# A change to a kernel

A Trainium2 kernel in Tile. Each change is traced through the code before it is run; then its result is given, and at the end why.

## The inputs

From the reference program:

~~~python
D_MODEL = 1024
BATCH = 1
SEQ = 256
DEPTH = 4
CHUNK = 64
N_MIXERS = 3
NORM_EPS = 1e-6
N_SUBLAYER_NORMS = 6
HG_EXPAND = 128
HG_HEADS = D_MODEL // HG_EXPAND
HG_F_DIM = HG_HEADS * HG_EXPAND
HG_V_DIM = D_MODEL // HG_HEADS
HG_BLOCK = 16
HG_MID = HG_BLOCK // 2
DA_HEAD_DIM = 64
DA_HEADS = D_MODEL // (2 * DA_HEAD_DIM)
DA_Q_BLOCK = 128
POOL_WINDOWS = (2, 4, 8, 16)
POOL_GROUPS = len(POOL_WINDOWS)
POOL_GROUP_DIM = D_MODEL // POOL_GROUPS
D_FF = 2816
N_A = (DEPTH + 2) // 3
N_B = (DEPTH + 1) // 3
N_C = DEPTH // 3
kernel_name = "hybrid_hgrn2_diffattn_pool_macaron"
_drawn_inputs = setup_inputs
def setup_inputs(seed: int = 0) -> dict:
    key = jax.random.key(seed)
    ks = jax.random.split(key, 18)
    f32 = jnp.float32
    def dense(k, shape, fan_in):
        return jax.random.normal(k, shape, f32) * fan_in ** -0.5
    def gain(k, shape, s=0.05):
        return 1.0 + s * jax.random.normal(k, shape, f32)
    G, C = POOL_GROUPS, POOL_GROUP_DIM
    return {
        "x": jax.random.normal(ks[0], (BATCH, SEQ, D_MODEL), f32),
        "norm_gains": gain(ks[1], (DEPTH, N_SUBLAYER_NORMS, D_MODEL)),
        "ffn1_w_in": dense(ks[2], (DEPTH, D_MODEL, 2 * D_FF), D_MODEL),
        "ffn1_w_out": dense(ks[3], (DEPTH, D_FF, D_MODEL), D_FF),
        "ffn2_w_in": dense(ks[4], (DEPTH, D_MODEL, 2 * D_FF), D_MODEL),
        "ffn2_w_out": dense(ks[5], (DEPTH, D_FF, D_MODEL), D_FF),
        "hgrn_w_in": dense(ks[6], (N_A, D_MODEL, 2 * HG_F_DIM + 2 * D_MODEL), D_MODEL),
        "hgrn_gnorm": gain(ks[7], (N_A, HG_V_DIM)),
        "hgrn_w_out": dense(ks[8], (N_A, D_MODEL, D_MODEL), D_MODEL),
        "hgrn_lb_raw": 0.5 * jax.random.normal(ks[9], (DEPTH, HG_F_DIM), f32),
        "diff_w_in": dense(ks[10], (N_B, D_MODEL, 3 * D_MODEL), D_MODEL),
        "diff_lambda": 0.1 * jax.random.normal(ks[11], (N_B, 4, DA_HEAD_DIM), f32),
        "diff_subln": gain(ks[12], (N_B, 2 * DA_HEAD_DIM)),
        "diff_w_out": dense(ks[13], (N_B, D_MODEL, D_MODEL), D_MODEL),
        "pool_w_in": dense(ks[14], (N_C, D_MODEL, D_MODEL), D_MODEL),
        "pool_w_group": dense(ks[15], (N_C, G, C, C), C),
        "pool_scale": gain(ks[16], (N_C, D_MODEL), 0.1),
        "pool_w_out": dense(ks[17], (N_C, D_MODEL, D_MODEL), D_MODEL),
    }
def setup_inputs(seed=0):
    import zlib
    import numpy as np
    out = dict(_drawn_inputs(seed))
    spreads = {}
    factors = {}
    for name, (base, spread) in spreads.items():
        noise = np.random.default_rng([zlib.crc32(name.encode()), seed]).standard_normal(out[name].shape)
        drawn = base * np.exp(spread * noise) if base else spread * noise
        out[name] = __import__('jax').numpy.asarray(drawn.astype(out[name].dtype))
    for name, factor in factors.items():
        out[name] = (out[name] * factor).astype(out[name].dtype)
    return out
~~~

## The kernel

This version passes the check below.

~~~python
import math
from contextlib import ExitStack
import numpy as np
import concourse.bass as bass
import concourse.tile as tile
from concourse import mybir
F32 = mybir.dt.float32
F32R = mybir.dt.float32r
BF16 = mybir.dt.bfloat16
U32 = mybir.dt.uint32
AF = mybir.ActivationFunctionType
ALU = mybir.AluOpType
AX = mybir.AxisListType
P = 128
D = 1024
KD = D // P
SEQ = 256
NT = SEQ // P
DEPTH = 4
DFF = 2816
FC = 256
NFC = DFF // FC
EPS = 1e-6
HEADS = 8
HP = HEADS // 2
LEVELS = (16, 32, 64)
WINDOWS = (2, 4, 8, 16)
DA_LAYER = 1
LAM_INIT = 0.8 - 0.6 * math.exp(-0.3 * DA_LAYER)
MASKED = 1e30
PIECES = 10
OUTS = 6
RAWS = 3
LAG = 100
C_IDENT = 0
C_TRI = 128
C_MASK = C_TRI + 768
C_DIST = C_MASK + 256
C_BAND = C_DIST + 384
C_ALL = C_BAND + 12 * 128
def constants():
    c = np.zeros((P, C_ALL), np.float32)
    s = np.arange(P)[:, None]
    t = np.arange(P)[None, :]
    c[:, C_IDENT:C_IDENT + P] = s == t
    same = (s // 16) == (t // 16)
    tri = [same * ((s <= t).astype(np.float32) - (s <= 16 * (t // 16) + 8))]
    for ln in LEVELS:
        mid = (t // (2 * ln)) * 2 * ln + ln
        tri.append(np.where(t >= mid, (s >= mid) & (s <= t), (s > t) & (s < mid)))
    tri += [s > t, s <= t]
    c[:, C_TRI:C_TRI + 768] = np.concatenate(tri, 1)
    one = same & (s <= t)
    masks = [one]
    for ln in LEVELS[:2]:
        left = np.concatenate([(s >= g) & (s < g + ln) & np.ones((1, ln), bool)
                               for g in range(0, P, 2 * ln)], 1)
        masks.append(left)
    c[:, C_MASK:C_MASK + 256] = np.concatenate(masks, 1)
    for tile_, col, n in ((0, 0, P), (1, P, 2 * P)):
        q = tile_ * P + np.arange(P)[:, None]
        k = np.arange(n)[None, :]
        dist = np.abs(q - k).astype(np.float32)
        c[:, C_DIST + col:C_DIST + col + n] = np.where(k // 64 <= q // 64, dist, MASKED)
    for g, w in enumerate(WINDOWS):
        for b, (qs, ks) in enumerate(((0, 0), (P, P), (P, 0))):
            tq = qs + t
            sk = ks + s
            cnt = np.minimum(tq + 1, w).astype(np.float32)
            band = ((sk <= tq) & (sk > tq - w)) / cnt - (sk == tq)
            col = C_BAND + (g * 3 + b) * P
            c[:, col:col + P] = band
    return c
def grouped(w, cols):
    out = []
    for runs in cols:
        a = np.concatenate([w[..., a:b] for a, b in runs], -1)
        a = a.reshape(w.shape[:-2] + (2, 4, P, 512))
        out.append(np.moveaxis(a, -2, -3))
    a = np.stack(out, -5)
    return np.ascontiguousarray(a.reshape(a.shape[:-2] + (2048,)))
def paired(w):
    a = w.reshape(w.shape[:-2] + (w.shape[-2] // 256, 2, P, D))
    a = np.moveaxis(a, -2, -3)
    return np.ascontiguousarray(a.reshape(a.shape[:-2] + (2 * D,)))
FFN_COLS = [((c * FC, c * FC + FC), (DFF + c * FC, DFF + c * FC + FC)) for c in range(NFC)]
HG_COLS = []
for _p in range(HP):
    for _a, _b in ((1, 3), (0, 2)):
        HG_COLS.append(((_a * D + _p * 256, _a * D + _p * 256 + 256),
                        (_b * D + _p * 256, _b * D + _p * 256 + 256)))
DA_COLS = [((p * 256, p * 256 + 256), (D + p * 256, D + p * 256 + 256)) for p in range(HP)]
DA_COLS.insert(0, ((2 * D, 2 * D + 512),))
DA_COLS.append(((2 * D + 512, 3 * D),))
POOL_COLS = [((0, 512),), ((512, 1024),)]
class Trunk:
    def __init__(self, ctx, tc, a, out, plan):
        self.ctx, self.tc, self.nc, self.a, self.out = ctx, tc, tc.nc, a, out
        self.plan = plan
        pool = lambda name, bufs=1, **kw: ctx.enter_context(tc.tile_pool(name=name, bufs=bufs, **kw))
        psum = bass.MemoryType.PSUM
        self.fix = pool("fix")
        self.raw = pool("raw", RAWS)
        self.wp = pool("wp", PIECES)
        self.xp = pool("xp", 2)
        self.hp = pool("hp", 16)
        self.gp = pool("gp", 1)
        self.nm = pool("nm", 1)
        self.sm = pool("sm", 4)
        self.accp = pool("accp", 2, space=psum)
        self.s1p = pool("s1p", 2, space=psum)
        self.trp = pool("trp", 2, space=psum)
        self.pending, self.block, self.turns = [], 0, []
        self.units, self.loaded, self.ready, self.live, self.place = [], [], [], {"in": 0, "out": 0}, None
    def room(self, kind):
        if kind == "in":
            return self.live["in"] + 2 <= PIECES
        return kind == self.place and self.live["out"] + 2 <= OUTS
    def fetch(self, parts=1):
        src, kind, gain = self.units.pop(0)
        r = self.raw.tile([P, 2048], F32, name="raw")
        for n in range(parts):
            s = slice(n * 2048 // parts, (n + 1) * 2048 // parts)
            self.nc.sync.dma_start(r[:, s], src[:, s])
        self.loaded.append((r, kind, gain))
    def pump(self):
        nc = self.nc
        while True:
            did = False
            while self.units and len(self.loaded) < RAWS:
                self.fetch()
                did = True
            if self.loaded and self.room(self.loaded[0][1]):
                r, kind, gain = self.loaded.pop(0)
                pool, bufs = (self.wp, PIECES) if kind == "in" else (self.mx, OUTS)
                unit = []
                low = self.tc.high_priority(offset=-LAG)
                low.__enter__()
                for j in range(2):
                    wh = pool.tile([P, 1024], F32R, name="wh", bufs=bufs)
                    wl = pool.tile([P, 1024], F32R, name="wl", bufs=bufs)
                    x = r[:, j * 1024:(j + 1) * 1024]
                    if gain is None:
                        nc.scalar.copy(wh, x)
                        nc.vector.tensor_sub(wl, x, wh.bitcast(F32))
                    else:
                        for k in range(2):
                            s, g = slice(k * 512, k * 512 + 512), self.gains[:, gain + 2 * j + k:gain + 2 * j + k + 1]
                            nc.scalar.activation(wh[:, s], x[:, s], AF.Copy, scale=g)
                            nc.vector.scalar_tensor_tensor(wl[:, s], x[:, s], g, wh[:, s].bitcast(F32),
                                                           op0=ALU.mult, op1=ALU.subtract)
                    unit.append((wh, wl))
                low.__exit__(None, None, None)
                self.ready.append((unit, kind))
                self.live["in" if kind == "in" else "out"] += 2
                did = True
            if not did:
                return
    def take(self, n):
        while len(self.ready) < n:
            k = len(self.ready)
            self.pump()
            assert len(self.ready) > k, "weight buffers"
        got, self.ready = self.ready[:n], self.ready[n:]
        return [u for u, _ in got]
    def free(self, n, kind="in"):
        self.live[kind] -= 2 * n
        self.pump()
    def in_units(self, w, i, j, n):
        g = (i * 3 + j // 2) * KD
        return [[(w[c, 0], "in", g), (w[c, 1], "in", g + 4)] for c in range(n)]
    def passes(self, out, left, lc, right, rc, start, stop):
        (ah, al), (bh, bl) = left, right
        trio = ((ah, bh), (ah, bl), (al, bh))
        for i, (x, y) in enumerate(trio):
            self.nc.tensor.matmul(out, lhsT=x[:, lc], rhs=y[:, rc],
                                  start=start and i == 0, stop=stop and i == 2)
    def project(self, t, units):
        ps = self.s1p.tile([P, 512], F32, name="s1")
        pieces = [p for u in units for p in u]
        for k in range(KD):
            self.passes(ps, self.xT[t], slice(k * P, (k + 1) * P), pieces[k // 2],
                        slice((k % 2) * 512, (k % 2) * 512 + 512), k == 0, k == KD - 1)
        return ps
    def emit_out(self, acc, hT, unit, first, last, js=range(2)):
        if last:
            for n in range(2):
                for j in range(2):
                    self.passes(acc[:, n * 512:(n + 1) * 512], hT, slice(j * P, (j + 1) * P), unit[j],
                                slice(n * 512, (n + 1) * 512), False, j == 1)
            return
        for j in js:
            for a, b in ((0, 0), (0, 1), (1, 0)):
                for n in range(2):
                    s = slice(n * 512, (n + 1) * 512)
                    self.nc.tensor.matmul(acc[:, s], lhsT=hT[a][:, j * P:(j + 1) * P], rhs=unit[j][b][:, s],
                                          start=first and j + a + b == 0, stop=False)
    def transposed(self, srcs):
        ps = self.trp.tile([P, 512], F32, name="tr")
        for j, s in enumerate(srcs):
            self.nc.tensor.transpose(ps[:, j * P:(j + 1) * P], s, self.ident)
        return ps
    def split_T(self, src):
        nc = self.nc
        ps = self.transposed([src[:, :P], src[:, P:]])
        hh = self.hp.tile([P, 256], F32R, name="hT")
        hl = self.hp.tile([P, 256], F32R, name="hT")
        nc.scalar.copy(hh, ps[:, :256])
        nc.vector.tensor_sub(hl, ps[:, :256], hh.bitcast(F32))
        return hh, hl
    def rsqrt(self, ss, n, post=1.0):
        nc, sm = self.nc, self.sm
        x, o = sm.tile([P, 2], F32, name="rx"), sm.tile([P, 2], F32, name="ro")
        w = ss[0].shape[1]
        x, o, scale = x[:, :w], o[:, :w], 1.0 / (post * post)
        if len(ss) > 1:
            nc.gpsimd.tensor_add(x, ss[0], ss[1])
            ss = [x]
        nc.gpsimd.tensor_scalar(x, ss[0], scale / n, scale * EPS, op0=ALU.mult, op1=ALU.add)
        nc.gpsimd.tensor_tensor(o, x, self.power[:, :w], op=ALU.pow)
        return o
    def pre(self, t):
        nc = self.nc
        xh = self.xp.tile([P, D], F32R, name="xTh")
        xl = self.xp.tile([P, D], F32R, name="xTl")
        for n in range(2):
            s = slice(n * 512, (n + 1) * 512)
            ps = self.transposed([self.h[t][:, n * 512 + j * P:n * 512 + (j + 1) * P] for j in range(4)])
            with self.tc.high_priority():
                nc.scalar.copy(xh[:, s], ps)
                nc.vector.tensor_sub(xl[:, s], ps, xh[:, s].bitcast(F32))
        self.xT[t] = (xh, xl)
    def factors(self, t):
        junk = self.nm.tile([P, D], BF16, name="junk")
        ss = self.sm.tile([P, 1], F32, name="ss")
        self.nc.scalar.activation(junk, self.h[t], AF.Square, accum_out=ss)
        self.rs[t] = self.rsqrt([ss], D)
    def residual(self, t, acc, gpost, last, half):
        nc = self.nc
        with self.tc.high_priority():
            junk = self.nm.tile([P, D], BF16, name="junk")
            tt = self.nm.tile([P, D], F32, name="tt")
            ss = self.sm.tile([P, 2], F32, name="ss2")
            for n in range(2):
                a = slice(n * 512, n * 512 + 512)
                nc.scalar.activation(junk[:, a], acc[:, a], AF.Square, accum_out=ss[:, n:n + 1])
                nc.vector.tensor_mul(tt[:, a], acc[:, a], gpost[:, a])
            r = self.rsqrt([ss[:, 0:1], ss[:, 1:2]], D, half)
            h = self.h[t]
            for n in range(4):
                s = slice(n * 256, (n + 1) * 256)
                nc.vector.scalar_tensor_tensor(h[:, s], tt[:, s], r, h[:, s], op0=ALU.mult, op1=ALU.add)
                if last:
                    (nc.sync, nc.scalar)[n % 2].dma_start(self.out[0, t * P:(t + 1) * P, s], h[:, s])
        if not last:
            self.turns.append(t)
    def turn(self):
        while self.turns:
            t = self.turns.pop(0)
            self.pre(t)
            self.factors(t)
    def run(self):
        nc, a = self.nc, self.a
        for kind, i, j in self.plan:
            self.units += getattr(self, kind + "_units")(i, j)
        self.h, self.xT, self.rs = [], [None] * NT, [None] * NT
        self.ident = self.fix.tile([P, P], F32, name="ident")
        nc.scalar.dma_start(self.ident, a["consts"][:, C_IDENT:C_IDENT + P])
        self.gains = self.fix.tile([P, DEPTH * 3 * KD], F32, name="gains")
        nc.scalar.dma_start(self.gains, a["pre_gains"])
        self.power = self.fix.tile([P, 2], F32, name="power")
        nc.gpsimd.memset(self.power, -0.5)
        for t in range(NT):
            h = self.fix.tile([P, D], F32, name=f"h{t}")
            for n in range(2):
                s = slice(n * 512, (n + 1) * 512)
                nc.sync.dma_start(h[:, s], a["x"][0, t * P:(t + 1) * P, s])
            self.h.append(h)
            if t == 0:
                self.fetch(2)
                self.fetch(2)
        self.pre(0)
        self.factors(0)
        self.pump()
        self.pre(1)
        self.factors(1)
        if any(k == "hgrn" and i > 0 for k, i, j in self.plan):
            self.lower_bound()
        for n, (kind, i, j) in enumerate(self.plan):
            gpost = self.gp.tile([P, D], F32, name="gpost")
            nc.sync.dma_start(gpost, a["post_gains"][i, j // 2].partition_broadcast(P))
            half = 1.0 if j == 2 else 0.5
            self.close = lambda t, acc: self.residual(t, acc, gpost, n + 1 == len(self.plan), half)
            with self.tc.tile_pool(name=kind, bufs=1) as self.mx:
                getattr(self, kind)(i, j)
    def ffn_units(self, i, j):
        w = "ffn1" if j == 0 else "ffn2"
        a, b = self.a[w + "_w_in"][i], self.a[w + "_w_out"][i]
        ins = self.in_units(a, i, j, NFC)
        u = []
        for c in range(NFC + 1):
            if c < NFC:
                u += ins[c]
            if c:
                u.append((b[c - 1], (i, j), None))
        return u
    def glu(self, t, ps):
        nc = self.nc
        sig = self.mx.tile([P, FC], F32, name="sig")
        hh = self.mx.tile([P, FC], F32, name="hh", bufs=2)
        r = self.rs[t]
        nc.scalar.activation(sig, ps[:, :FC], AF.Sigmoid, scale=r)
        nc.vector.scalar_tensor_tensor(sig, ps[:, :FC], r, sig, op0=ALU.mult, op1=ALU.mult)
        nc.vector.scalar_tensor_tensor(hh, ps[:, FC:], r, sig, op0=ALU.mult, op1=ALU.mult)
        return hh
    def ffn(self, i, j):
        self.place = (i, j)
        acc, left = [None, None], {}
        hT, win, wout = {}, {}, {}
        def used(key, kind):
            left[key] = left.get(key, 0) + 1
            if left[key] == NT:
                self.free(1 if kind == "out" else 2, kind)
        def first(c, t):
            if c not in win:
                win[c] = self.take(2)
                if c:
                    wout[c - 1], = self.take(1)
            ps = self.project(t, win[c])
            used(("in", c), "in")
            g = self.glu(t, ps)
            self.turn()
            return g
        def second(c, t, js=range(2)):
            if c == 0:
                acc[t] = self.accp.tile([P, D], F32, name="acc")
            if c not in wout:
                wout[c], = self.take(1)
            self.emit_out(acc[t], hT[c, t], wout[c], c == 0, c == NFC - 1, js)
            if 1 in js:
                used(("out", c), "out")
        e = NFC - 1
        todo = "p00 p10 t00 p01 t10 p11 t01 s00 t11 s01"
        for c in range(2, e):
            todo += f" p{c}0 p{c}1 t{c}0"
            todo += f" s{c - 1}0 s{c - 1}1 t{c}1" if c < e - 1 else f" t{c}1"
        for t in range(NT):
            todo += f" p{e}{t} s{e - 2}{t} a{e - 1}{t} t{e}{t} b{e - 1}{t} s{e}{t} c0{t}"
        g = {}
        for step in todo.split():
            what, c, t = step[0], int(step[1:-1]), int(step[-1])
            if what == "p":
                g[c, t] = first(c, t)
            elif what == "t":
                hT[c, t] = self.split_T(g.pop((c, t)))
            elif what in "sab":
                second(c, t, {"s": (0, 1), "a": (0,), "b": (1,)}[what])
            else:
                self.close(t, acc[t])
        self.place = None
    def later(self, key, stage, lag=1):
        self.pending.append((key, self.block + lag, stage))
    def tick(self):
        self.block += 1
        due = sorted((x for x in self.pending if x[1] <= self.block), key=lambda x: x[0])
        self.pending = [x for x in self.pending if x[1] > self.block]
        for key, _, stage in due:
            after, lag = stage() or (None, 0)
            if after is not None:
                self.later(key, after, lag)
    def mix_out(self, oT):
        units = self.take(4)
        for t in range(NT):
            acc = self.accp.tile([P, D], F32, name="acc")
            for p in range(4):
                while (p, t) not in oT:
                    self.tick()
                self.emit_out(acc, oT[p, t], units[p], p == 0, p == 3)
                if t == NT - 1:
                    self.free(1)
                elif p < 3:
                    self.tick()
                if p == 1:
                    self.turn()
            self.close(t, acc)
            self.tick()
    def head_norm(self, o, gate):
        nc = self.nc
        junk = self.nm.tile([P, D], BF16, name="junk")
        ss = self.sm.tile([P, 2], F32, name="hss")
        for h in range(2):
            s = slice(h * P, (h + 1) * P)
            nc.scalar.activation(junk[:, s], o[:, s], AF.Square, accum_out=ss[:, h:h + 1])
        r = self.rsqrt([ss], P)
        on = self.mx.tile([P, 256], F32, name="on")
        for h in range(2):
            s = slice(h * P, (h + 1) * P)
            nc.vector.scalar_tensor_tensor(on[:, s], o[:, s], r[:, h:h + 1], gate[:, s],
                                           op0=ALU.mult, op1=ALU.mult)
        return on
    def hgrn_units(self, i, j):
        a, b = self.a["hgrn_w_in"][i // 3], self.a["hgrn_w_out"][i // 3]
        u = sum(self.in_units(a, i, j, 2 * HP), [])
        return u + [(b[p], "in", None) for p in range(4)]
    def lower_bound(self):
        nc = self.nc
        dram = self.ctx.enter_context(self.tc.tile_pool(name="dram", bufs=1, space=bass.MemoryType.DRAM))
        self.lbs = dram.tile([2, D], F32, name="lbs")
        raw = self.fix.tile([P, DEPTH, 8], F32, name="lbraw")
        nc.sync.dma_start(raw, self.a["hgrn_lb_raw"].rearrange("l (p j) -> p l j", j=8))
        m = self.fix.tile([P, 8], F32, name="lbm")
        nc.vector.tensor_max(m, raw[:, 0], raw[:, 1])
        nc.vector.tensor_max(m, m, raw[:, 2])
        nc.vector.tensor_max(m, m, raw[:, 3])
        for l in range(DEPTH):
            nc.vector.tensor_sub(raw[:, l], raw[:, l], m)
        nc.scalar.activation(raw, raw, AF.Exp)
        up = self.fix.tile([P, 8], F32, name="lbup")
        nc.vector.tensor_add(up, raw[:, 1], raw[:, 2])
        nc.vector.tensor_add(up, up, raw[:, 3])
        nc.vector.tensor_add(m, up, raw[:, 0])
        nc.vector.reciprocal(m, m)
        lb = self.fix.tile([P, 2, 8], F32, name="lb2")
        nc.vector.tensor_mul(lb[:, 0], up, m)
        nc.vector.tensor_scalar(lb[:, 1], lb[:, 0], -1.0, 1.0, op0=ALU.mult, op1=ALU.add)
        nc.sync.dma_start(self.lbs.rearrange("l (p j) -> p l j", j=8), lb)
    def hgrn(self, i, j):
        nc, mx = self.nc, self.mx
        raw = mx.tile([P, 1280], F32, name="e", bufs=2)[:, :768]
        nc.sync.dma_start(raw, self.a["consts"][:, C_TRI:C_TRI + 768])
        self.tri = mx.tile([P, 768], F32R, name="tri")
        nc.vector.tensor_copy(self.tri, raw)
        mraw = self.nm.tile([P, D], F32, name="tt")[:, :256]
        nc.sync.dma_start(mraw, self.a["consts"][:, C_MASK:C_MASK + 256])
        self.mask = mx.tile([P, 256], U32, name="mask")
        nc.vector.tensor_copy(self.mask, mraw)
        self.gn = mx.tile([P, P], F32, name="gn")
        nc.sync.dma_start(self.gn, self.a["hgrn_gnorm"][i // 3].partition_broadcast(P))
        oT, st = {}, {}
        lbs, units = {}, {}
        def block(c, p, t):
            if (c, p) not in units:
                units[c, p] = self.take(2)
                if c == "a":
                    lbs[p] = None
                    if i:
                        lbs[p] = mx.tile([P, 2, 256], F32, name="lb")
                        nc.sync.dma_start(lbs[p], self.lbs[:, p * 256:(p + 1) * 256].partition_broadcast(P))
            ps = self.project(t, units[c, p])
            if t == NT - 1:
                self.free(2)
            self.tick()
            if c == "a":
                self.hg_gates(p, t, ps, st, lbs[p])
                for b in (t,) if p == 0 else range(NT) if t else ():
                    self.hg_logs(p, b, st)
                    self.later(2 * p + b, lambda b=b: self.hg_decays(p, b, st), 1 if p == 0 else 1 + b)
            else:
                self.hg_keys(p, t, ps, st)
                self.later(2 * p + t, lambda: self.hg_products(p, t, st, oT))
            self.turn()
        for p in range(HP):
            for c, t in (("a", 0), ("b", 0), ("a", 1), ("b", 1)) if p == 0 else (("a", 0), ("a", 1), ("b", 0), ("b", 1)):
                block(c, p, t)
        self.mix_out(oT)
    def hg_gates(self, p, t, ps, st, lb):
        nc, mx, r = self.nc, self.mx, self.rs[t]
        new = lambda name, w=256, dt=F32, bufs=2: mx.tile([P, w], dt, name=name, bufs=bufs)
        kg = new("kg", 512, bufs=3)
        nc.scalar.activation(kg, ps, AF.Sigmoid, scale=r)
        k, gate = kg[:, :256], kg[:, 256:]
        if lb is not None:
            nc.vector.tensor_mul(k, k, lb[:, 1])
            nc.vector.tensor_add(k, k, lb[:, 0])
        nc.vector.scalar_tensor_tensor(gate, ps[:, 256:], r, gate, op0=ALU.mult, op1=ALU.mult)
        gate2 = gate.rearrange("p (h v) -> p h v", h=2)
        nc.vector.tensor_mul(gate2, gate2, self.gn.unsqueeze(1).broadcast_to([P, 2, P]))
        st[p, t] = dict(gate=gate, k=k)
    def hg_logs(self, p, t, st):
        nc, mx = self.nc, self.mx
        k = st[p, t]["k"]
        new = lambda name, dt=F32, bufs=2: mx.tile([P, 256], dt, name=name, bufs=bufs)
        lf = new("lf", bufs=1)
        nc.scalar.activation(lf, k, AF.Ln)
        nc.vector.tensor_scalar(k, k, -1.0, 1.0, op0=ALU.mult, op1=ALU.add)
        lh, ll = new("lh", dt=F32R), new("ll", dt=F32R)
        nc.scalar.copy(lh, lf)
        nc.vector.tensor_sub(ll, lf, lh.bitcast(F32))
        st[p, t]["lf"] = lh, ll
    def hg_decays(self, p, t, st):
        nc, mx = self.nc, self.mx
        s = st[p, t]
        e = mx.tile([P, 1280], F32, name="e", bufs=2).rearrange("p (h c) -> p h c", h=2)
        en = mx.tile([P, 2, P], F32, name="en", bufs=2)
        for h in range(2):
            cs = self.accp.tile([P, D], F32, name="acc")
            for n, part in enumerate(s["lf"]):
                lhs = part[:, h * P:(h + 1) * P]
                nc.tensor.matmul(cs[:, :512], lhsT=lhs, rhs=self.tri[:, :512], start=n == 0, stop=n == 1)
                nc.tensor.matmul(cs[:, 512:640], lhsT=lhs, rhs=self.tri[:, 512 + t * P:640 + t * P],
                                 start=n == 0, stop=n == 1)
            nc.scalar.activation(e[:, h], cs[:, :640], AF.Exp)
            nc.scalar.activation(en[:, h], cs[:, :P], AF.Exp, scale=-1.0)
        s["e"], s["en"] = e, en
    def hg_keys(self, p, t, ps, st):
        nc, mx, r = self.nc, self.mx, self.rs[t]
        s = st[p, t]
        q = mx.tile([P, 256], F32, name="q", bufs=2)
        nc.scalar.activation(q, ps[:, :256], AF.Copy, scale=r)
        v = mx.tile([P, 256], F32, name="v", bufs=4)
        nc.vector.tensor_scalar_mul(v, ps[:, 256:], r)
        s["v"], s["q"] = v, q
    def hg_products(self, p, t, st, oT):
        nc, mx = self.nc, self.mx
        s = st[p, t]
        q, k = s["q"], s["k"]
        tr = self.transposed([q[:, :P], q[:, P:], k[:, :P], k[:, P:]])
        qk = mx.tile([P, 4, P], F32, name="qk", bufs=2)
        nc.scalar.copy(qk, tr.rearrange("p (a b) -> p a b", a=4))
        e, en = s["e"], s["en"]
        qT, kT = qk[:, 0:2], qk[:, 2:4]
        new = lambda name, bufs=1: mx.tile([P, 2, P], F32, name=name, bufs=bufs)
        qr, kr = new("qr"), new("kr")
        nc.vector.tensor_mul(qr, qT, e[:, :, :P])
        nc.vector.tensor_mul(kr, kT, en)
        cross = new("cross", 3)
        nc.vector.tensor_mul(cross, qT if t else kT, e[:, :, 512:640])
        s["cross"] = cross
        mix = []
        for n, ln in enumerate(LEVELS):
            m = new(f"mix{n}")
            cut = lambda a: a.rearrange("p h (s two l) -> p h s two l", two=2, l=ln)
            ev = e[:, :, (n + 1) * P:(n + 2) * P]
            for side, src in ((0, kT), (1, qT)):
                nc.vector.tensor_mul(cut(m)[:, :, :, side], cut(src)[:, :, :, side], cut(ev)[:, :, :, side])
            mix.append(m)
        s["qr"], s["kr"], s["mix"] = qr, kr, mix
        return (lambda: self.hg_scores(p, t, st, oT)), 1
    def hg_scores(self, p, t, st, oT):
        nc, mx = self.nc, self.mx
        s = st[p, t]
        qr, kr, mix, cross = s["qr"], s["kr"], s["mix"], s["cross"]
        new = lambda name: mx.tile([P, 2, P], F32, name=name)
        sc = self.accp.tile([P, D], F32, name="acc")
        for h in range(2):
            nc.tensor.matmul(sc[:, h * P:(h + 1) * P], lhsT=kr[:, h], rhs=qr[:, h], start=True, stop=True)
            if t:
                nc.tensor.matmul(sc[:, 256 + h * P:256 + (h + 1) * P], lhsT=st[p, 0]["cross"][:, h],
                                 rhs=cross[:, h], start=True, stop=True)
            for n, ln in enumerate(LEVELS):
                right = mix[n][:, h].rearrange("p (s two l) -> p s two l", two=2, l=ln)[:, :, 1]
                nc.tensor.matmul(sc[:, 512 + n * P + h * 64:512 + n * P + h * 64 + 64], lhsT=mix[n][:, h],
                                 rhs=right, start=True, stop=True)
        at = new("at")
        nc.gpsimd.memset(at, 0.0)
        nc.vector.copy_predicated(out=at, mask=self.mask[:, :P].unsqueeze(1).broadcast_to([P, 2, P]),
                                  data=sc[:, :256].rearrange("p (h t) -> p h t", h=2))
        for n, ln in enumerate(LEVELS):
            right = at.rearrange("p h (s two l) -> p h s two l", two=2, l=ln)[:, :, :, 1]
            data = sc[:, 512 + n * P:640 + n * P].rearrange("p (h s l) -> p h s l", h=2, l=ln)
            if ln == 64:
                nc.vector.tensor_copy(right[:64], data[:64])
            else:
                m = self.mask[:, P + n * 64:P + n * 64 + 64].rearrange("p (s l) -> p s l", l=ln)
                m = m.unsqueeze(1).broadcast_to([P, 2, 64 // ln, ln])
                nc.vector.copy_predicated(out=right, mask=m, data=data)
        s["at"] = at
        if t:
            s["ax"] = new("ax")
            nc.scalar.copy(s["ax"], sc[:, 256:512].rearrange("p (h t) -> p h t", h=2))
        return (lambda: self.hg_out(p, t, st, oT)), 1
    def hg_out(self, p, t, st, oT):
        nc = self.nc
        s = st[p, t]
        at, ax, v = s["at"], s.get("ax"), s["v"]
        o = self.trp.tile([P, 512], F32, name="tr")
        for h in range(2):
            hs = slice(h * P, (h + 1) * P)
            nc.tensor.matmul(o[:, hs], lhsT=at[:, h], rhs=v[:, hs], start=True, stop=t == 0)
            if t:
                nc.tensor.matmul(o[:, hs], lhsT=ax[:, h], rhs=st[p, 0]["v"][:, hs], start=False, stop=True)
        on = self.head_norm(o, s["gate"])
        def turn():
            oT[p, t] = self.split_T(on)
        return turn, 1
    def diff_units(self, i, j):
        a, b = self.a["diff_w_in"][i // 3], self.a["diff_w_out"][i // 3]
        u = sum(self.in_units(a, i, j, 2 + HP), [])
        return u + [(b[p], "in", None) for p in range(4)]
    def diff(self, i, j):
        nc, mx = self.nc, self.mx
        dist = mx.tile([P, 384], F32, name="dist")
        nc.sync.dma_start(dist, self.a["consts"][:, C_DIST:C_DIST + 384])
        sub = mx.tile([P, P], F32, name="sub")
        nc.sync.dma_start(sub, self.a["diff_subln"][i // 3].partition_broadcast(P))
        sub2 = mx.tile([P, 2, P], F32, name="sub2")
        nc.vector.tensor_scalar_mul(sub2, sub.unsqueeze(1).broadcast_to([P, 2, P]), 1.0 - LAM_INIT)
        lam = mx.tile([P, 2, 2, 64], F32, name="lam")
        nc.sync.dma_start(lam.rearrange("p a b c -> p (a b c)"), self.a["diff_lambda"][i // 3]
                          .rearrange("a b -> (a b)").partition_broadcast(P))
        lp = mx.tile([P, 2, 64], F32, name="lp")
        nc.vector.tensor_mul(lp, lam[:, :, 0], lam[:, :, 1])
        lsum = mx.tile([P, 2], F32, name="lsum")
        nc.vector.tensor_reduce(lsum, lp, axis=AX.X, op=ALU.add)
        nc.scalar.activation(lsum, lsum, AF.Exp)
        nlam = mx.tile([P, 1], F32, name="nlam")
        nc.vector.tensor_sub(nlam, lsum[:, 1:2], lsum[:, 0:1])
        nc.vector.tensor_scalar_add(nlam, nlam, -LAM_INIT)
        v = [mx.tile([P, D], F32, name=f"v{t}") for t in range(NT)]
        oT, st, rs8 = {}, {}, {}
        def values(c, t, ps):
            nc.scalar.activation(v[t][:, c * 512:(c + 1) * 512], ps, AF.Copy, scale=self.rs[t])
        def keys(p, t, ps):
            qk = mx.tile([P, 512], F32, name="qk", bufs=2)
            if t not in rs8:
                rs8[t] = mx.tile([P, 1], F32, name=f"rs8{t}")
                nc.vector.tensor_scalar_mul(rs8[t], self.rs[t], 0.125)
            nc.scalar.activation(qk[:, :256], ps[:, :256], AF.Copy, scale=rs8[t])
            nc.vector.tensor_scalar_mul(qk[:, 256:], ps[:, 256:], self.rs[t])
            self.later(2 * p + t, lambda: turn(p, t, qk))
        def turn(p, t, qk):
            tr = self.transposed([qk[:, n * P:(n + 1) * P] for n in range(4)])
            qT = mx.tile([P, 2, P], F32, name="qT", bufs=3)
            nc.scalar.copy(qT, tr[:, :256].rearrange("p (a b) -> p a b", a=2))
            if t == 0:
                st[p] = mx.tile([P, 2, SEQ], F32, name="kT", bufs=3)
            nc.vector.tensor_copy(st[p][:, :, t * P:(t + 1) * P], tr[:, 256:].rearrange("p (a b) -> p a b", a=2))
            return (lambda: scores(p, t, qT)), 1
        def scores(p, t, qT):
            n = (t + 1) * P
            ws = []
            for h in range(2):
                head = 2 * p + h
                sc = self.accp.tile([P, 2, 512], F32, name="acc")
                for g in range(2):
                    gs = slice(g * 64, g * 64 + 64)
                    nc.tensor.matmul(sc[:, g, :n], lhsT=qT[gs, h], rhs=st[p][gs, h, :n], start=True, stop=True)
                s = mx.tile([P, 2, n], F32, name=f"s{t}", bufs=2)
                d = dist[:, t * P:t * P + n].unsqueeze(1).broadcast_to([P, 2, n])
                nc.vector.scalar_tensor_tensor(s, d, -2.0 ** -(head + 1), sc[:, :, :n], op0=ALU.mult, op1=ALU.add)
                mneg = self.sm.tile([P, 2], F32, name="mneg")
                nc.vector.tensor_reduce(mneg, s, axis=AX.X, op=ALU.max, negate=True)
                sums = self.sm.tile([P, 2], F32, name="sums")
                for g in range(2):
                    nc.scalar.activation(s[:, g], s[:, g], AF.Exp, bias=mneg[:, g:g + 1],
                                         accum_out=sums[:, g:g + 1])
                rec = self.sm.tile([P, 2], F32, name="rec")
                nc.vector.reciprocal(rec, sums)
                nc.vector.tensor_mul(rec[:, 1:2], rec[:, 1:2], nlam)
                w = mx.tile([P, n], F32, name=f"w{t}", bufs=2)
                nc.vector.tensor_scalar_mul(w, s[:, 1], rec[:, 1:2])
                nc.vector.scalar_tensor_tensor(w, s[:, 0], rec[:, 0:1], w, op0=ALU.mult, op1=ALU.add)
                ws.append(w)
            return (lambda: flip(p, t, ws)), 1
        def flip(p, t, ws):
            n = t + 1
            tr = self.transposed([w[:, b * P:(b + 1) * P] for w in ws for b in range(n)])
            wT = mx.tile([P, 2 * n, P], F32, name=f"wT{t}")
            nc.scalar.copy(wT, tr[:, :2 * n * P].rearrange("p (a b) -> p a b", b=P))
            return (lambda: attend(p, t, wT)), 2 if p == 2 else 1
        def attend(p, t, wT):
            o = self.trp.tile([P, 512], F32, name="tr")
            for h in range(2):
                for b in range(t + 1):
                    nc.tensor.matmul(o[:, h * P:(h + 1) * P], lhsT=wT[:, h * (t + 1) + b],
                                     rhs=v[b][:, (2 * p + h) * P:(2 * p + h + 1) * P], start=b == 0, stop=b == t)
            on = self.head_norm(o, sub2.rearrange("p a b -> p (a b)"))
            def last():
                oT[p, t] = self.split_T(on)
            return last, 1
        blocks = "v00 q00 v01 q01 q10 q11 q20 q21 q30 q31 v10 v11"
        units = {}
        for b in blocks.split():
            what, c, t = b[0], int(b[1]), int(b[2])
            if (what, c) not in units:
                units[what, c] = self.take(2)
            ps = self.project(t, units[what, c])
            if t == NT - 1:
                self.free(2)
            if what == "v":
                values(c, t, ps)
            self.tick()
            if what == "q":
                keys(c, t, ps)
            self.turn()
        self.mix_out(oT)
    def pool_units(self, i, j):
        a, b = self.a["pool_w_in"][i // 3], self.a["pool_w_out"][i // 3]
        u = sum(self.in_units(a, i, j, 2), [])
        return u + [(b[p], "in", None) for p in range(4)]
    def pool(self, i, j):
        nc, mx = self.nc, self.mx
        band = mx.tile([P, 4, 3, P], F32, name="band")
        nc.sync.dma_start(band.rearrange("p a b c -> p (a b c)"), self.a["consts"][:, C_BAND:C_ALL])
        wg = mx.tile([P, 4, 2, 256], F32, name="wg")
        nc.sync.dma_start(wg, self.a["pool_w_group"][i // 3])
        psc = mx.tile([P, KD], F32, name="psc")
        nc.sync.dma_start(psc, self.a["pool_scale"][i // 3])
        oT, us = {}, {}
        def spread(c, t):
            tr = self.trp.tile([P, 512], F32, name="tr")
            for b in range(4):
                g, bs = 2 * c + b // 2, slice(b * P, (b + 1) * P)
                nc.tensor.matmul(tr[:, bs], lhsT=us[c, t][:, bs], rhs=band[:, g, t], start=True, stop=t == 0)
                if t:
                    nc.tensor.matmul(tr[:, bs], lhsT=us[c, 0][:, bs], rhs=band[:, g, 2], start=False, stop=True)
            pT = mx.tile([P, 512], F32, name="pT", bufs=2)
            nc.vector.tensor_copy(pT, tr)
            return (lambda: group(c, t, pT)), 1
        def group(c, t, pT):
            y = self.accp.tile([P, D], F32, name="acc")
            for gl in range(2):
                hh = self.hp.tile([P, 256], F32R, name="hT")
                hl = self.hp.tile([P, 256], F32R, name="hT")
                for e in range(2):
                    ys = y[:, (gl * 2 + e) * P:(gl * 2 + e + 1) * P]
                    for b in range(2):
                        nc.tensor.matmul(ys, lhsT=wg[:, 2 * c + gl, b, e * P:(e + 1) * P],
                                         rhs=pT[:, (gl * 2 + b) * P:(gl * 2 + b + 1) * P],
                                         start=b == 0, stop=b == 1)
                    es = slice(e * P, (e + 1) * P)
                    sc = psc[:, (2 * c + gl) * 2 + e:(2 * c + gl) * 2 + e + 1]
                    nc.scalar.activation(hh[:, es], ys, AF.Copy, scale=sc)
                    nc.vector.scalar_tensor_tensor(hl[:, es], ys, sc, hh[:, es].bitcast(F32),
                                                   op0=ALU.mult, op1=ALU.subtract)
                oT[2 * c + gl, t] = (hh, hl)
        units = [self.take(2) for c in range(2)]
        for t in range(NT):
            for c in range(2):
                ps = self.project(t, units[c])
                if t == NT - 1:
                    self.free(2)
                self.tick()
                us[c, t] = mx.tile([P, 512], F32, name="u", bufs=4)
                nc.scalar.activation(us[c, t], ps, AF.Copy, scale=self.rs[t])
                self.later(2 * c + t, lambda c=c, t=t: spread(c, t))
                self.turn()
        self.mix_out(oT)
PLAN = []
for _i in range(DEPTH):
    PLAN += [("ffn", _i, 0), (("hgrn", "diff", "pool")[_i % 3], _i, 2), ("ffn", _i, 4)]
def arrange(inputs):
    a = {k: np.ascontiguousarray(v) for k, v in inputs.items()}
    for w in ("ffn1", "ffn2"):
        a[w + "_w_in"] = grouped(a[w + "_w_in"], FFN_COLS)
        a[w + "_w_out"] = paired(a[w + "_w_out"])
    a["hgrn_w_in"] = grouped(a["hgrn_w_in"], HG_COLS)
    a["diff_w_in"] = grouped(a["diff_w_in"], DA_COLS)
    a["pool_w_in"] = grouped(a["pool_w_in"], POOL_COLS)
    for w in ("hgrn", "diff", "pool"):
        a[w + "_w_out"] = paired(a[w + "_w_out"])
    g = a["pool_w_group"]
    a["pool_w_group"] = np.ascontiguousarray(np.moveaxis(g.reshape(g.shape[0], 4, 2, P, 256), -2, 1))
    a["pool_scale"] = np.ascontiguousarray(np.moveaxis(a["pool_scale"].reshape(-1, KD, P), -1, -2))
    a["consts"] = constants()
    g = a.pop("norm_gains")
    a["pre_gains"] = np.ascontiguousarray(g[:, 0::2].reshape(-1, P).T)
    a["post_gains"] = np.ascontiguousarray(g[:, 1::2])
    return a
def trunk(tc, aps, out, plan=PLAN):
    with ExitStack() as ctx:
        Trunk(ctx, tc, aps, out, plan).run()
def kernel(**inputs):
    import concourse.bacc as bacc
    from concourse.bass_utils import run_bass_kernel_spmd
    a = arrange(inputs)
    nc = bacc.Bacc("TRN2", target_bir_lowering=False, num_devices=1)
    arrays = {f"in_{k}_dram": v for k, v in a.items()}
    aps = {k: nc.dram_tensor(f"in_{k}_dram", v.shape, mybir.dt.from_np(v.dtype), kind="ExternalInput").ap()
           for k, v in a.items()}
    out = nc.dram_tensor("out_0_dram", (1, SEQ, D), F32, kind="ExternalOutput").ap()
    with tile.TileContext(nc) as tc:
        trunk(tc, aps, out)
    r = run_bass_kernel_spmd(nc, [arrays], core_ids=[0])
    return r.results[0]["out_0_dram"]
~~~

## The check

Each version is built for the chip and then run in the instruction-level simulator with its race detector on. The run must end, and the outputs must be finite and agree with the reference within bounds. A version can fail by a data race, a semaphore race, a deadlock, NaN or inf, wrong values, a read of memory that it has not written, or a refusal by the build. The simulator fills memory that was never written with NaN and refuses most reads of bytes that still belong to an earlier tile. Tile gives a tile its slot at its first write; tiles of one tag take their slots in the order in which the code first writes them, while other ready work may be reordered; a deadlock over slots is found when the kernel is built. The race detector takes semaphore waits and drains, with what follows from them, as order. Queue order serves between TensorE's matmuls and transposes, except in the row-tile case below; on another engine it does not order a compute instruction's write after an earlier compute instruction's read, whatever the distance. It also counts as data races, when nothing orders them, two engines on one PSUM bank and 32-partition quadrant, reads included; two matmuls from different row tiles of one tiling mode into one bank and quadrant; and two Pool instructions in which different Q7 cores both read or both write the same 16 partitions, the cores being counted from each operand's start partition. A wait on an engine's compute instruction covers its earlier compute instructions. Most reads of SBUF or PSUM bytes last written under another tensor's name are refused, padding included.

## Change 1, to the kernel above

~~~diff
--- before.py
+++ after.py
@@ -368,30 +368,39 @@
             after, lag = stage() or (None, 0)
             if after is not None:
                 self.later(key, after, lag)
-    def mix_out(self, oT):
-        units = self.take(4)
-        for t in range(NT):
-            acc = self.accp.tile([P, D], F32, name="acc")
-            for p in range(4):
-                while (p, t) not in oT:
-                    self.tick()
-                self.emit_out(acc, oT[p, t], units[p], p == 0, p == 3)
-                if t == NT - 1:
-                    self.free(1)
-                elif p < 3:
-                    self.tick()
-                if p == 1:
-                    self.turn()
-            self.close(t, acc)
+    def mix_out(self, oT, order="00 10 20 30 01 11 21 31"):
+        units, acc = self.take(4), {}
+        order = [(int(x[0]), int(x[1])) for x in order.split()]
+        for n, (p, t) in enumerate(order):
+            if p == 0:
+                acc[t] = self.accp.tile([P, D], F32, name="acc")
+            while (p, t) not in oT:
+                self.tick()
+            self.emit_out(acc[t], oT[p, t], units[p], p == 0, p == 3)
+            if t == NT - 1:
+                self.free(1)
+            if p == 3:
+                self.close(t, acc[t])
             self.tick()
-    def head_norm(self, o, gate):
+            if n and order[n - 1] == (3, 0):
+                self.turn_soon = 1
+            elif getattr(self, "turn_soon", 0):
+                self.turn_soon = 0
+                self.turn()
+    def head_norm(self, o, gate, eps=None):
         nc = self.nc
         junk = self.nm.tile([P, D], BF16, name="junk")
         ss = self.sm.tile([P, 2], F32, name="hss")
         for h in range(2):
             s = slice(h * P, (h + 1) * P)
-            nc.scalar.activation(junk[:, s], o[:, s], AF.Square, accum_out=ss[:, h:h + 1])
-        r = self.rsqrt([ss], P)
+            nc.scalar.activation(junk[:, s], o[:, s], AF.Square, accum_out=ss[:, h:h + 1],
+                                 scale=1.0 if eps is None else P ** -0.5)
+        if eps is None:
+            r = self.rsqrt([ss], P)
+        else:
+            r = self.sm.tile([P, 2], F32, name="ro")
+            nc.gpsimd.tensor_add(ss, ss, eps)
+            nc.gpsimd.tensor_tensor(r, ss, self.power, op=ALU.pow)
         on = self.mx.tile([P, 256], F32, name="on")
         for h in range(2):
             s = slice(h * P, (h + 1) * P)
@@ -628,43 +637,48 @@
             return (lambda: scores(p, t, qT)), 1
         def scores(p, t, qT):
             n = (t + 1) * P
-            ws = []
+            sc = self.accp.tile([P, D], F32, name="acc")[:, :4 * n].rearrange("p (h g k) -> p h g k", h=2, g=2)
+            s = mx.tile([P, 2, 2, n], F32, name=f"s{t}")
+            mneg, sums = (self.sm.tile([P, 2, 2], F32, name=x) for x in ("mneg", "sums"))
             for h in range(2):
-                head = 2 * p + h
-                sc = self.accp.tile([P, 2, 512], F32, name="acc")
                 for g in range(2):
                     gs = slice(g * 64, g * 64 + 64)
-                    nc.tensor.matmul(sc[:, g, :n], lhsT=qT[gs, h], rhs=st[p][gs, h, :n], start=True, stop=True)
-                s = mx.tile([P, 2, n], F32, name=f"s{t}", bufs=2)
+                    nc.tensor.matmul(sc[:, h, g], lhsT=qT[gs, h], rhs=st[p][gs, h, :n], start=True, stop=True)
+            for h in range(2):
                 d = dist[:, t * P:t * P + n].unsqueeze(1).broadcast_to([P, 2, n])
-                nc.vector.scalar_tensor_tensor(s, d, -2.0 ** -(head + 1), sc[:, :, :n], op0=ALU.mult, op1=ALU.add)
-                mneg = self.sm.tile([P, 2], F32, name="mneg")
-                nc.vector.tensor_reduce(mneg, s, axis=AX.X, op=ALU.max, negate=True)
-                sums = self.sm.tile([P, 2], F32, name="sums")
+                nc.vector.scalar_tensor_tensor(s[:, h], d, -2.0 ** -(2 * p + h + 1), sc[:, h],
+                                               op0=ALU.mult, op1=ALU.add)
+                nc.vector.tensor_reduce(mneg[:, h], s[:, h], axis=AX.X, op=ALU.max, negate=True)
                 for g in range(2):
-                    nc.scalar.activation(s[:, g], s[:, g], AF.Exp, bias=mneg[:, g:g + 1],
-                                         accum_out=sums[:, g:g + 1])
-                rec = self.sm.tile([P, 2], F32, name="rec")
-                nc.vector.reciprocal(rec, sums)
-                nc.vector.tensor_mul(rec[:, 1:2], rec[:, 1:2], nlam)
-                w = mx.tile([P, n], F32, name=f"w{t}", bufs=2)
-                nc.vector.tensor_scalar_mul(w, s[:, 1], rec[:, 1:2])
-                nc.vector.scalar_tensor_tensor(w, s[:, 0], rec[:, 0:1], w, op0=ALU.mult, op1=ALU.add)
-                ws.append(w)
-            return (lambda: flip(p, t, ws)), 1
-        def flip(p, t, ws):
+                    nc.scalar.activation(s[:, h, g], s[:, h, g], AF.Exp, bias=mneg[:, h, g:g + 1],
+                                         accum_out=sums[:, h, g:g + 1])
+            def weigh():
+                rec, over, eps = (self.sm.tile([P, 2], F32, name=x) for x in ("rec", "over", "eps"))
+                nc.vector.reciprocal(rec, sums[:, :, 1])
+                nc.vector.scalar_tensor_tensor(over, sums[:, :, 0], nlam, rec, op0=ALU.mult, op1=ALU.mult)
+                ws = []
+                for h in range(2):
+                    w = mx.tile([P, n], F32, name=f"w{t}", bufs=2)
+                    nc.vector.scalar_tensor_tensor(w, s[:, h, 1], over[:, h:h + 1], s[:, h, 0],
+                                                   op0=ALU.mult, op1=ALU.add)
+                    ws.append(w)
+                nc.vector.scalar_tensor_tensor(eps, sums[:, :, 0], EPS, sums[:, :, 0], op0=ALU.mult, op1=ALU.mult)
+                return ws, eps
+            ws, eps = weigh()
+            return (lambda: flip(p, t, ws, eps)), 1
+        def flip(p, t, ws, eps):
             n = t + 1
             tr = self.transposed([w[:, b * P:(b + 1) * P] for w in ws for b in range(n)])
             wT = mx.tile([P, 2 * n, P], F32, name=f"wT{t}")
             nc.scalar.copy(wT, tr[:, :2 * n * P].rearrange("p (a b) -> p a b", b=P))
-            return (lambda: attend(p, t, wT)), 2 if p == 2 else 1
-        def attend(p, t, wT):
+            return (lambda: attend(p, t, wT, eps)), 2 if p == 2 else 1
+        def attend(p, t, wT, eps):
             o = self.trp.tile([P, 512], F32, name="tr")
             for h in range(2):
                 for b in range(t + 1):
                     nc.tensor.matmul(o[:, h * P:(h + 1) * P], lhsT=wT[:, h * (t + 1) + b],
                                      rhs=v[b][:, (2 * p + h) * P:(2 * p + h + 1) * P], start=b == 0, stop=b == t)
-            on = self.head_norm(o, sub2.rearrange("p a b -> p (a b)"))
+            on = self.head_norm(o, sub2.rearrange("p a b -> p (a b)"), eps)
             def last():
                 oT[p, t] = self.split_T(on)
             return last, 1
@@ -683,7 +697,7 @@
             if what == "q":
                 keys(c, t, ps)
             self.turn()
-        self.mix_out(oT)
+        self.mix_out(oT, "00 10 20 01 30 11 21 31")
     def pool_units(self, i, j):
         a, b = self.a["pool_w_in"][i // 3], self.a["pool_w_out"][i // 3]
         u = sum(self.in_units(a, i, j, 2), [])
~~~

### Trace

1. The hunks in order.
- `mix_out`: takes an `order` string and keeps `acc[t]` (tag `acc`, pool `accp`, 2 slots of 2 banks) in a dict. It ticks after every step and moves `turn()` to two steps after (3,0) through `turn_soon`.
- `head_norm`: gains an `eps` operand. With it, Square gets `scale=P ** -0.5`, and two GpSimd instructions write `ss` and a tile of tag `ro`.
- `scores`: one `acc` tile for both heads, viewed `[:, :4 * n]` as (h, g, k). Also one `s{t}` tile with a single slot, and `mneg` and `sums` of shape [P, 2, 2].
- `weigh`: new `sm` tags `over` and `eps`, unnormalised weights `w`, and `eps` passed through `flip` and `attend`.
- `diff` calls `mix_out` with "00 10 20 01 30 11 21 31".

2. PSUM layout of the score matmuls, before the change. The tile was `[P, 2, 512]` per head, written at `sc[:, g, :n]`. So g=0 began at column 0 (first bank) and g=1 at column 512 (second bank). Each half of a head had a bank to itself.

3. The layout after the change. The view is `[:, :4 * n].rearrange("p (h g k) -> p h g k", h=2, g=2)`, so (h, g) starts at column (2h+g)·n. A bank holds 512 fp32 columns.
- t=0, n=128: (0,0) at 0–127, (0,1) at 128–255, (1,0) at 256–383, (1,1) at 384–511. All four are in the first bank.
- t=1, n=256: (0,0) at 0–255 and (0,1) at 256–511 share the first bank. (1,0) at 512–767 and (1,1) at 768–1023 share the second.

No output crosses a bank boundary, and 4n ≤ 1024 stays inside the tile.

4. Which array tile does each matmul use? The line is `nc.tensor.matmul(sc[:, h, g], lhsT=qT[gs, h], rhs=st[p][gs, h, :n], start=True, stop=True)` with `gs = slice(g * 64, g * 64 + 64)`. For g=0 both operands start at partition 0 with K=64, and for g=1 at partition 64 with K=64. The Trainium skill, TensorE: Matmul & The Clock Gate, states that the row position of a tile follows the start partition of `lhsT` and `rhs`, and that matmuls in distinct row groups run concurrently. `lhsT` has 128 columns, so each output covers partitions 0–127, all four quadrants. The g=0 and g=1 matmuls are thus different row tiles of one tiling mode (64 rows by 128 columns).

5. Does anything order (h, 0) before (h, 1)? The four matmuls now stand back to back in one loop, with no instruction of another engine between them in the code. They write disjoint columns, and (h,1) reads nothing that (h,0) writes. Both read the same `qT` tile, written by one `nc.scalar.copy`, and the same `kT` tile. The waits that release (0,0) therefore release (0,1) as well. What remains is queue order on TensorE, which the check accepts except across row tiles. The Trainium skill, PSUM — Partial Sum Buffer, says that different row tiles cannot use one bank at the same time, that software must keep them apart, and that two such writes into one bank and quadrant raise the collision error. Tile gives two TensorE instructions queue order only. At the first call, `scores(0, 0)` in layer 1, row tile 0 writes columns 0–127 and row tile 64 writes columns 128–255 of the same bank on all quadrants, unordered. This is a PSUM bank conflict, present at every (p, t).

6. Accumulation bits in the shared bank. Every score matmul has `start=True, stop=True` and nothing accumulates. A later `start` clears bits and leaves data alone, so the packing by itself would not corrupt values.

7. The arithmetic of `weigh`. With e0, e1 the exponentials and S0, S1 their sums, the old weight was e0/S0 + nlam·e1/S1. Now `over` = S0·nlam/S1 and `w` = e1·over + e0, which is S0 times the old weight. So `o` is scaled by S0 per query row and head. `eps` = S0·EPS·S0. In `head_norm`, Square with scale P^-0.5 accumulates sum(o²)/128 = S0²·mean. Adding `eps` gives S0²(mean + EPS), and the power −0.5 divides S0 back out. In `attend`, `o` has query tokens on partitions, as `eps` does, and column h matches head h. The values agree with the old formula.

8. New operands. `sums[:, h, g:g + 1]` and `mneg[:, h, g:g + 1]` are [P, 1] slices. `sums[:, :, 1]` is a strided SBUF read of two elements, both written by the Exp accumulators before `weigh`. The reduce writes `mneg[:, h]` before it is used as bias. The two new GpSimd lines touch `ss`, `eps`, `self.power` and `r`, all in SBUF, all [P, 2] from partition 0, so each core keeps its own 16 partitions.

9. Slots of `eps` (pool `sm`, 4 slots). A tile lives from `scores` to `attend`: two ticks, three for p=2. Ticks are numbered by block 1 to 12. `keys` runs after ticks 2, 4, 5, 6, 7, 8, 9, 10 for (0,0), (0,1), (1,0), (1,1), (2,0), (2,1), (3,0), (3,1).
- `scores` follows two ticks later: 4, 6, 7, 8, 9, 10, 11, 12.
- `attend` runs at 6, 8, 9, 10, 12, 13, 13, 14.
- At tick 12 `attend(2,0)` (key 4) is traced before `scores(3,1)` (key 7), leaving (2,1), (3,0), (3,1) live.

The peak is three of four slots. `s{t}` with one slot is fully consumed inside `scores`.

10. Slots of `acc` under the new order. The last `scores` is at tick 12, inside the block loop, so no score tile is requested while `acc[0]` and `acc[1]` are both open. The oT entries appear at ticks 7, 9, 10, 11, 13, 14, 14, 15.
- Step "00" opens `acc[0]` and ticks to 13, "10" ticks to 14, "20" to 15.
- "01" opens `acc[1]`, and "30" closes tile 0.

Two accumulators fill two slots. For `hgrn` and `pool` the default order opens `acc[1]` only after `close(0)`, as before, with one extra tick after (3,0) being the old tick after `close`. The `while` loop at (3,0) ticks as it did.

11. The moved `turn()`. Default order: n=4 sets `turn_soon`, and n=5, the step with p=1 and t=1, calls `turn()`, the same place as before. The dropped call at p=1, t=0 found `self.turns` empty, because the block loops had already drained it. In the diff order (3,0) is n=4, the flag is set at n=5 and `turn()` runs at n=6, after `close(0)`. The flag ends at 0 each time. Tile 1 is turned by `first` in the next `ffn` after "p00", before "p01" projects it. `free(1)` still runs four times, each after both tiles have used `units[p]`, since "01" follows "00" and "31" follows "30".

12. Weighing. The algebra, the slot counts and the reordered `mix_out` close. The build has legal operands and no slot cycle was found. The fault that remains is step 5: the g=0 and g=1 score matmuls come from row tiles 0 and 64 and now share one bank and all quadrants, with only queue order between them. It holds on every schedule and is met at the first `scores` of layer 1. The forecast is a data race reported as a PSUM bank conflict on `acc`.

Verdict before the run: it fails with a data race (chance of passing: 4 in 100).

### Result

The version failed with a data race.

~~~text
PsumBankConflict: PSUM bank conflict (core 0): PE WRITE(acc_6780) and the earlier PE WRITE(acc_6780) both use PSUM bank 2, partitions 0-31, and nothing orders them: the earlier instruction is PE instruction #3377 and engine PE is only synchronized with PE instructions through #3352. PSUM collision: two Tensor Engine matmuls from different row tiles (stationary operands at SBUF partitions 0 and 64, tiling mode 64x128) write the same PSUM bank quadrant (partitions 0-127 and 0-127) without ordering. The PE array runs different row tiles of one tiling mode concurrently; on trn2 this is NRT error 1004 (PSUM_COLLISION) at 4 or more fp32 columns per matmul and silently wrong sums at 1-2 columns.
Prior Instruction I-6784 :  PE Matmult wait:S[DVE_49]>=886 out=[dt.float32@acc_6780_set:[[1024, 128], [1, 128]]] in=[dt.float32@kT_6725_set:[[512, 64], [1, 128]], dt.float32@qT_6723_set:[[256, 64], [1, 128]]] start_tensor_calc=True stop_tensor_calc=True tile_size=(64, 128) tile_position=(0, 0) 
Current Instruction I-6785 :  PE Matmult out=[dt.float32@acc_6780_set+128:[[1024, 128], [1, 128]]] in=[dt.float32@kT_6725_set+32768:[[512, 64], [1, 128]], dt.float32@qT_6723_set+16384:[[256, 64], [1, 128]]] start_tensor_calc=True stop_tensor_calc=True tile_size=(64, 128) tile_position=(64, 0) 
~~~

## Trying a fix

Step 5 found this fault. I-6784 at `tile_position=(0, 0)` and I-6785 at `(64, 0)` are its g=0 and g=1 matmuls, at columns 0 and 128 of `acc_6780`, both in bank 2. The column view that change 1 gave `sc` must put g outermost, one bank for each row tile; no other matmul slices its stationary partitions.

~~~diff
--- before.py
+++ after.py
@@ -638,5 +638,5 @@
         def scores(p, t, qT):
             n = (t + 1) * P
-            sc = self.accp.tile([P, D], F32, name="acc")[:, :4 * n].rearrange("p (h g k) -> p h g k", h=2, g=2)
+            sc = self.accp.tile([P, 2, 512], F32, name="acc")[:, :, :2 * n].rearrange("p g (h k) -> p h g k", h=2)
             s = mx.tile([P, 2, 2, n], F32, name=f"s{t}")
             mneg, sums = (self.sm.tile([P, 2, 2], F32, name=x) for x in ("mneg", "sums"))
~~~

Output (h, g) now starts at column 512g + h·n. Row tile 0 stays in the first bank and row tile 64 in the second; with n at most 256, 2n fits 512 columns. `sc[:, h]` still gives [P, 2, n], now with step 512. Tile size and slot counts stay as traced. The reordered view may be refused, or the collision may have hidden a fault in `weigh` or `mix_out`; both look unlikely. Chance of passing: 87 in 100.

The patched version passed the check.

The run confirms that one bank per row tile clears the collision, and that no further fault of change 1 shows in the simulator; the patched version was not run on a chip. The patch cures the fault and adds no order. `weigh`, the shared `acc` tile and the reordered `mix_out` are all kept, and nothing of the change is given up. No run tested those parts alone, and the printed code shows no other place to mend.

## Why change 1 failed

The rule that decides the case comes from the message and from the Trainium skill, PSUM — Partial Sum Buffer, which agree: different row tiles of one tiling mode may not write one bank and quadrant at the same time, and software must order them. Before the change `[P, 2, 512]` with `sc[:, g, :n]` kept each row tile in its own bank. A chip would be harmed: at 128 columns both sources give error 1004.

The trace in hindsight. Step 5 decided it, resting on the columns of step 3 and the row tiles of step 4. Step 10 miscounts the ticks of the default order: the tick after (3,0) is the old one after `close`, not an extra one, and the added ticks follow (0,1), (1,1) and (2,1). They change nothing, since in `hgrn` and `pool` no stage is pending by then. The patched version leaves `weigh`, `eps`, `head_norm` and `mix_out` unchanged and passed, which supports steps 7 to 11 in the simulator, apart from that count.

To carry over. When several matmul outputs are packed into one PSUM tile, compute the bank and quadrants of each output and the start partition of its operands; matmuls of one tiling mode whose operands start at partitions 0 and 64 with K=64, and whose outputs share a quadrant, need different banks or an explicit order.
